# RWKV pair phase: token-shift scaling, decay and gate affines, and key scaling moved from the vector engine to the scalar engine

A Trainium2 kernel in raw Bass, reviewed for correctness before it was run.

## The reference

~~~python
import jax, jax.numpy as jnp
from jax import lax
import numpy as np
D_MODEL = 1024
BATCH = 1
SEQ = 1024
DEPTH = 1
MIX_WIDTH = D_MODEL
CONV_CH = MIX_WIDTH // 2
CONV_GROUPS = 8
CONV_WIDTH = 31
RWKV_HEAD = 64
RWKV_CH = MIX_WIDTH - CONV_CH
RWKV_HEADS = RWKV_CH // RWKV_HEAD
LORA_W = 32
LORA_A = 32
LORA_V = 32
LORA_G = 96
RWKV_IN = 3 * RWKV_CH + LORA_W + LORA_A + LORA_G
IN_COLS = 2 * CONV_CH + RWKV_IN
N_GROUPS = 4
EXPERTS_PER_GROUP = 8
N_EXPERTS = N_GROUPS * EXPERTS_PER_GROUP
TOP_K = 2
EXPERT_FF = 512
MOE_BLOCK = 512
PLE_DIM = 256
NORM_EPS = 1e-6
LN_EPS = 1e-5
GN_EPS = 64e-5
kernel_name = "hymba_conformer_rwkv7_hmoe"
def rms_norm(x, g):
    x32 = x.astype(jnp.float32)
    y = x32 * lax.rsqrt(jnp.mean(x32 * x32, axis=-1, keepdims=True) + NORM_EPS)
    return (y * g.astype(jnp.float32)).astype(x.dtype)
def token_shift(z):
    return jnp.pad(z, ((0, 0), (1, 0), (0, 0)))[:, :-1, :]
def conformer_conv(z, conv_w, conv_b, ln_g, ln_b):
    val, gate = jnp.split(z, 2, axis=-1)
    u = val * jax.nn.sigmoid(gate)
    u = lax.conv_general_dilated(
        u, conv_w[:, None, :].astype(u.dtype), window_strides=(1,),
        padding=[(CONV_WIDTH - 1, 0)],
        dimension_numbers=('NWC', 'WIO', 'NWC'),
        feature_group_count=CONV_CH) + conv_b
    u32 = u.astype(jnp.float32)
    mean = jnp.mean(u32, axis=-1, keepdims=True)
    var = jnp.mean(jnp.square(u32 - mean), axis=-1, keepdims=True)
    un = (u32 - mean) * lax.rsqrt(var + LN_EPS) * ln_g.astype(jnp.float32) + ln_b.astype(jnp.float32)
    return jax.nn.silu(un).astype(z.dtype)
def rwkv7_scan(r, w, k, v, a_vec, b_vec):
    Bb, Ss, H, N = r.shape
    def step(state, inp):
        r_t, w_t, k_t, v_t, a_t, b_t = inp
        sa = jnp.einsum('bhvk,bhk->bhv', state, a_t)
        state = (state * w_t[:, :, None, :]
                 + sa[..., None] * b_t[:, :, None, :]
                 + v_t[..., None] * k_t[:, :, None, :])
        y_t = jnp.einsum('bhvk,bhk->bhv', state, r_t)
        return state, y_t
    xs = tuple(jnp.moveaxis(t, 1, 0) for t in (r, w, k, v, a_vec, b_vec))
    s0 = jnp.zeros((Bb, H, N, N), jnp.float32)
    _, ys = lax.scan(step, s0, xs)
    return jnp.moveaxis(ys, 0, 1)
def rwkv7_time_mix(z, v_first, mu, w0, w2, a0, a2, g2, k_k, k_a, r_k, gn_g, gn_b, vres):
    Bb, Ss, _ = z.shape
    f32 = jnp.float32
    zs = z + (token_shift(z) - z) * mu
    r, k, v, w_lo, a_lo, g_lo = jnp.split(
        zs, [RWKV_CH, 2 * RWKV_CH, 3 * RWKV_CH, 3 * RWKV_CH + LORA_W,
             3 * RWKV_CH + LORA_W + LORA_A], axis=-1)
    w = -jax.nn.softplus(-(w0 + jnp.tanh(w_lo) @ w2)) - 0.5
    decay = jnp.exp(-jnp.exp(w.astype(f32)))
    if vres is None:
        v_first = v
    else:
        v0, v1, v2 = vres
        v = v + (v_first - v) * jax.nn.sigmoid(v0 + (v @ v1) @ v2)
    a = jax.nn.sigmoid(a0 + a_lo @ a2)
    g = jax.nn.sigmoid(g_lo) @ g2
    hs = (Bb, Ss, RWKV_HEADS, RWKV_HEAD)
    kk = (k * k_k).astype(f32).reshape(hs)
    kk = kk / jnp.maximum(jnp.sqrt(jnp.sum(kk * kk, axis=-1, keepdims=True)), 1e-12)
    k = k * (1.0 + (a - 1.0) * k_a)
    r_h = r.astype(f32).reshape(hs)
    k_h = k.astype(f32).reshape(hs)
    v_h = v.astype(f32).reshape(hs)
    a_h = a.astype(f32).reshape(hs)
    y = rwkv7_scan(r_h, decay.reshape(hs), k_h, v_h, -kk, kk * a_h)
    mean = jnp.mean(y, axis=-1, keepdims=True)
    var = jnp.mean(jnp.square(y - mean), axis=-1, keepdims=True)
    y = (y - mean) * lax.rsqrt(var + GN_EPS)
    y = y * gn_g.astype(f32).reshape(RWKV_HEADS, RWKV_HEAD) + gn_b.astype(f32).reshape(RWKV_HEADS, RWKV_HEAD)
    y = y + jnp.sum(r_h * k_h * r_k.astype(f32), axis=-1, keepdims=True) * v_h
    y = y.reshape(Bb, Ss, RWKV_CH).astype(z.dtype) * g
    return y, v_first
def hierarchical_moe(u, wg, bg, we, be, w_gate, w_up, w_down):
    Bb, Ss, D = u.shape
    t = u.reshape(-1, D)
    T = t.shape[0]
    glog = (t @ wg).astype(jnp.float32) + bg.astype(jnp.float32)
    gprob = jax.nn.softmax(glog, axis=-1)
    g_idx = jnp.argmax(glog, axis=-1)
    g_p = jnp.take_along_axis(gprob, g_idx[:, None], axis=1)[:, 0]
    elog_all = jnp.einsum('td,gde->tge', t, we).astype(jnp.float32) + be.astype(jnp.float32)
    elog = jnp.take_along_axis(elog_all, g_idx[:, None, None], axis=1)[:, 0]
    top_v, top_i = lax.top_k(elog, TOP_K)
    gate_w = jax.nn.softmax(top_v, axis=-1) * g_p[:, None]
    e_idx = g_idx[:, None].astype(jnp.int32) * EXPERTS_PER_GROUP + top_i.astype(jnp.int32)
    A = T * TOP_K
    n_blocks = -(-A // MOE_BLOCK) + N_EXPERTS
    P = n_blocks * MOE_BLOCK
    flat_e = e_idx.reshape(-1)
    order = jnp.argsort(flat_e)
    se = flat_e[order]
    tok = (order // TOP_K).astype(jnp.int32)
    gate = gate_w.reshape(-1)[order]
    counts = jnp.zeros((N_EXPERTS,), jnp.int32).at[flat_e].add(1)
    starts = jnp.cumsum(counts) - counts
    pcounts = (counts + MOE_BLOCK - 1) // MOE_BLOCK * MOE_BLOCK
    pend = jnp.cumsum(pcounts)
    pstarts = pend - pcounts
    dest = pstarts[se] + (jnp.arange(A, dtype=jnp.int32) - starts[se])
    buf_tok = jnp.full((P,), T, jnp.int32).at[dest].set(tok)
    buf_gate = jnp.zeros((P,), jnp.float32).at[dest].set(gate)
    blk_e = jnp.minimum(
        jnp.searchsorted(pend, jnp.arange(n_blocks, dtype=jnp.int32) * MOE_BLOCK, side='right'),
        N_EXPERTS - 1)
    t_pad = jnp.concatenate([t, jnp.zeros((1, D), t.dtype)], axis=0)
    xbuf = t_pad[buf_tok].reshape(n_blocks, MOE_BLOCK, D)
    def run_block(args):
        xb, e = args
        hid = jax.nn.silu(xb @ w_gate[e]) * (xb @ w_up[e])
        return hid @ w_down[e]
    ybuf = lax.map(run_block, (xbuf, blk_e)).reshape(P, D)
    ybuf = ybuf * buf_gate[:, None].astype(ybuf.dtype)
    out = jnp.zeros((T + 1, D), t.dtype).at[buf_tok].add(ybuf)[:T]
    return out.reshape(Bb, Ss, D)
def setup_inputs(seed: int = 0) -> dict:
    key = jax.random.key(seed)
    ks = iter(jax.random.split(key, 48))
    def nrm(shape, scale):
        return jax.random.normal(next(ks), shape, jnp.float32) * scale
    def gain(shape):
        return 1.0 + nrm(shape, 0.02)
    L = DEPTH
    Lv = DEPTH - 1
    return {
        "x": nrm((BATCH, SEQ, D_MODEL), 1.0),
        "p": nrm((DEPTH, BATCH, SEQ, PLE_DIM), 1.0),
        "mix_norm": gain((L, D_MODEL)),
        "w_in": nrm((L, D_MODEL, IN_COLS), D_MODEL ** -0.5),
        "conv_w": nrm((L, CONV_WIDTH, CONV_CH), CONV_WIDTH ** -0.5),
        "conv_b": nrm((L, CONV_CH), 0.01),
        "conv_ln_g": gain((L, CONV_CH)),
        "conv_ln_b": nrm((L, CONV_CH), 0.01),
        "rwkv_mu": jax.random.uniform(next(ks), (L, RWKV_IN), jnp.float32),
        "rwkv_w0": -1.5 + nrm((L, RWKV_CH), 0.5),
        "rwkv_w2": nrm((L, LORA_W, RWKV_CH), 0.1),
        "rwkv_a0": nrm((L, RWKV_CH), 0.1),
        "rwkv_a2": nrm((L, LORA_A, RWKV_CH), 0.1),
        "rwkv_g2": nrm((L, LORA_G, RWKV_CH), LORA_G ** -0.5),
        "rwkv_kk": 0.85 + nrm((L, RWKV_CH), 0.02),
        "rwkv_ka": 1.0 + nrm((L, RWKV_CH), 0.02),
        "rwkv_rk": nrm((L, RWKV_HEADS, RWKV_HEAD), 0.1),
        "rwkv_gn_g": gain((L, RWKV_CH)),
        "rwkv_gn_b": nrm((L, RWKV_CH), 0.01),
        "rwkv_v0": nrm((Lv, RWKV_CH), 0.1),
        "rwkv_v1": nrm((Lv, RWKV_CH, LORA_V), RWKV_CH ** -0.5),
        "rwkv_v2": nrm((Lv, LORA_V, RWKV_CH), 0.1),
        "w_out": nrm((L, MIX_WIDTH, D_MODEL), MIX_WIDTH ** -0.5),
        "ffn_norm": gain((L, D_MODEL)),
        "router_group_w": nrm((L, D_MODEL, N_GROUPS), D_MODEL ** -0.5),
        "router_group_b": nrm((L, N_GROUPS), 0.01),
        "router_expert_w": nrm((L, N_GROUPS, D_MODEL, EXPERTS_PER_GROUP), D_MODEL ** -0.5),
        "router_expert_b": nrm((L, N_GROUPS, EXPERTS_PER_GROUP), 0.01),
        "expert_w_gate": nrm((L, N_EXPERTS, D_MODEL, EXPERT_FF), D_MODEL ** -0.5),
        "expert_w_up": nrm((L, N_EXPERTS, D_MODEL, EXPERT_FF), D_MODEL ** -0.5),
        "expert_w_down": nrm((L, N_EXPERTS, EXPERT_FF, D_MODEL), EXPERT_FF ** -0.5),
        "ple_norm": gain((L, D_MODEL)),
        "ple_gate_w": nrm((L, D_MODEL, D_MODEL), D_MODEL ** -0.5),
        "ple_proj_w": nrm((L, PLE_DIM, D_MODEL), PLE_DIM ** -0.5),
        "final_norm": gain((D_MODEL,)),
    }
def reference(x, p, mix_norm, w_in, conv_w, conv_b, conv_ln_g, conv_ln_b,
              rwkv_mu, rwkv_w0, rwkv_w2, rwkv_a0, rwkv_a2, rwkv_g2, rwkv_kk, rwkv_ka,
              rwkv_rk, rwkv_gn_g, rwkv_gn_b, rwkv_v0, rwkv_v1, rwkv_v2, w_out,
              ffn_norm, router_group_w, router_group_b, router_expert_w, router_expert_b,
              expert_w_gate, expert_w_up, expert_w_down, ple_norm, ple_gate_w, ple_proj_w,
              final_norm):
    h = x
    v_first = None
    for i in range(DEPTH):
        u = rms_norm(h, mix_norm[i])
        z = u @ w_in[i]
        z_conv = z[..., :2 * CONV_CH]
        z_rwkv = z[..., 2 * CONV_CH:]
        y_conv = conformer_conv(z_conv, conv_w[i], conv_b[i], conv_ln_g[i], conv_ln_b[i])
        vres = None if i == 0 else (rwkv_v0[i - 1], rwkv_v1[i - 1], rwkv_v2[i - 1])
        y_rwkv, v_first = rwkv7_time_mix(
            z_rwkv, v_first, rwkv_mu[i], rwkv_w0[i], rwkv_w2[i], rwkv_a0[i], rwkv_a2[i],
            rwkv_g2[i], rwkv_kk[i], rwkv_ka[i], rwkv_rk[i], rwkv_gn_g[i], rwkv_gn_b[i], vres)
        h = h + jnp.concatenate([y_conv, y_rwkv], axis=-1) @ w_out[i]
        h = h + hierarchical_moe(rms_norm(h, ffn_norm[i]), router_group_w[i], router_group_b[i],
                                 router_expert_w[i], router_expert_b[i], expert_w_gate[i],
                                 expert_w_up[i], expert_w_down[i])
        gate = jax.nn.sigmoid(rms_norm(h, ple_norm[i]) @ ple_gate_w[i])
        h = h + gate * (p[i] @ ple_proj_w[i])
    return rms_norm(h, final_norm)
_drawn_inputs = setup_inputs
def setup_inputs(seed=0):
    import zlib
    import numpy as np
    out = dict(_drawn_inputs(seed))
    spreads = {}
    factors = {'conv_b': 3.213,
     'conv_ln_g': 3.378,
     'conv_ln_b': 5.113,
     'rwkv_kk': 8.0,
     'rwkv_ka': 4.146,
     'rwkv_gn_g': 3.844,
     'rwkv_gn_b': 8.0,
     'ffn_norm': 2.786,
     'router_group_b': 8.0,
     'router_expert_b': 3.954,
     'ple_norm': 8.0,
     'final_norm': 2.851}
    for name, (base, spread) in spreads.items():
        noise = np.random.default_rng([zlib.crc32(name.encode()), seed]).standard_normal(out[name].shape)
        drawn = base * np.exp(spread * noise) if base else spread * noise
        out[name] = __import__('jax').numpy.asarray(drawn.astype(out[name].dtype))
    for name, factor in factors.items():
        out[name] = (out[name] * factor).astype(out[name].dtype)
    return out
~~~

## The kernel before

This version passed the check below.

Parts that the change does not touch are left out, as marked.

~~~python
from contextlib import ExitStack
import numpy as np
import concourse.bass as bass
from concourse import mybir
F32 = mybir.dt.float32
BF16 = mybir.dt.bfloat16
I32 = mybir.dt.int32
U32 = mybir.dt.uint32
ALU = mybir.AluOpType
ACT = mybir.ActivationFunctionType
AX_X = mybir.AxisListType.X
P = 128
T = 1024
D = 1024
KT = D // P
TT = T // P
HALF = 512
PAIRS = 4
HD = 64
C = 64
NCH = T // C
TAPS = 31
G = 4
EPG = 8
E = G * EPG
FF = 512
BLK = 128
ARENA = 192
OVF = 15
OVF2 = (OVF + 1) // 2
NBLK = E + 2 * OVF2
ZEROS = NBLK + 2 * OVF2
PLE = 256
DECAY = float(np.exp(-0.5)) / 2.0
LEVELS = (2, 4, 8, 16, 32)
_cols = [("mixg", KT), ("mu_r", 4), ("mu_k", 4), ("mu_v", 4), ("w0", 4), ("a0", 4), ("kk", 4), ("ka", 4),
         ("rk", 4), ("gng", 4), ("gnb", 4), ("convb", 4), ("lng", 4), ("lnb", 4), ("convw", 4 * TAPS),
         ("mu_wa", 1), ("mu_g", 1), ("pleg", KT)]
# ... lines 39 to 42 left out
VEC = _n
# ... lines 44 to 50 left out
CST = _n
def constants():
    c = np.zeros((P, CST), np.float32)
    def put(name, a):
        a = np.asarray(a, np.float32)
        c[:a.shape[0], CCOL[name]:CCOL[name] + a.shape[1]] = a
    j = np.arange(P)[:, None] % C
    hj = np.arange(P)[:, None] // C
    t = np.arange(C)[None, :]
    both = lambda m: np.concatenate([m * (hj == 0), m * (hj == 1)], axis=1)
    put("ident", np.eye(P))
    put("istack", j == t)
    put("before", np.arange(P)[:, None] < np.arange(P)[None, :])
    put("ones", np.ones((P, P)))
    put("bones", hj == np.arange(P)[None, :] // C)
    put("sel2", hj == np.arange(2)[None, :])
    c[64:66, CCOL["selT2"]:CCOL["selT2"] + P] = np.arange(2)[:, None] == np.arange(P)[None, :] // C
    put("strict", j < t)
    put("strict2", both(j < t))
    put("incl2", both(j <= t))
    put("first2", both((j // 2 == t // 2) & (j < t)))
    put("levels2", np.concatenate([both((j // (2 * s) == t // (2 * s)) & (j % (2 * s) < s) & (t % (2 * s) >= s))
                                   for s in LEVELS], axis=1))
    put("ebase", np.broadcast_to(BLK * np.arange(E)[None, :], (P, E)))
    put("prefer4", np.broadcast_to(8.0 - np.arange(4)[None, :], (P, 4)))
    put("prefer8", np.broadcast_to(8.0 - np.arange(8)[None, :], (P, 8)))
    put("iotam", np.broadcast_to(np.arange(OVF)[None, :], (P, OVF)))
    return c
class Chain:
    def __init__(self, eng, sem):
        self.eng, self.sem, self.base, self.n = eng, sem, 0, 0
    def link(self, ins):
        self.n += 1
        ins.then_inc(self.sem, 1)
        self.eng.wait_ge(self.sem, self.base + self.n)
    def enter(self, i, per):
        self.outer, self.per = self.base + self.n, per
        self.base, self.n = self.outer + i * per, 0
    def leave(self, count):
        assert self.n == self.per, (self.n, self.per)
        self.base, self.n = self.outer + count * self.per, 0
def program(nc, t):
    with ExitStack() as ctx:
        def sb(name, shape, dt=F32, where=ctx):
            return where.enter_context(nc.sbuf_tensor(name, shape, dt))
        def sem(name):
            return ctx.enter_context(nc.semaphore(name))
        ps = ctx.enter_context(nc.psum_tensor("ps", [P, 8, HALF], F32))
        vec = sb("vec", [P, VEC])
        cst = sb("cst", [P, CST])
        sg_lo = sb("sg_lo", [96, T])
        eps_rms = sb("eps_rms", [P, 1])
        eps_ln = sb("eps_ln", [P, 1])
        eps_gn = sb("eps_gn", [P, 1])
        w0h = sb("w0h", [P, PAIRS])
        a0h = sb("a0h", [P, PAIRS])
        lngh = sb("lngh", [P, PAIRS])
        lnbh = sb("lnbh", [P, PAIRS])
        convwh = sb("convwh", [P, PAIRS * TAPS])
        reset = sb("reset", [P, T], BF16)
        ssq, std, rstd, ssq2, std2, rstd2 = (sb(f"stat{q}", [P, TT]) for q in range(6))
        gate = [sb(f"gate{q}", [P, TT]) for q in range(2)]
        slot = [sb(f"slot{q}", [P, TT], U32) for q in range(2)]
        ctl = sb("ctl", [1, OVF + 1], I32)
        PCH = sb("PCH", [P, NCH, PAIRS])
        def V(name, i=0, n=1, rows=P):
            return vec[0:rows, VCOL[name] + i:VCOL[name] + i + n]
        def VD(name, i):
            return vec[:, bass.ds(i + VCOL[name], 1)]
        def flat(x):
            return x[:, :, :].rearrange("p a c -> p (a c)")
        def flat2(x):
            return x.rearrange("p a b c -> p (a b c)")
        def twice(x):
            return x.unsqueeze(2).to_broadcast([P, PAIRS, 2, C])
        def over_pairs(m):
            return m.unsqueeze(1).to_broadcast([P, PAIRS, C])
        def over_pairs2(m):
            return m.rearrange("p (a c) -> p a c", a=2).unsqueeze(1).to_broadcast([P, PAIRS, 2, C])
        def K(name, n=None, rows=P):
            w = dict(_ccols)[name]
            return cst[0:rows, CCOL[name]:CCOL[name] + (n or w)]
        arena = sb("arena", [P, ARENA * 256])
        class Region:
            def __init__(self, kib):
# ... lines 136 to 151 left out
        wa2 = m.take(P, rows=2 * 32)
        zr, zk, zv = (m.take(T + 1) for _ in range(3))
        zval = m.take(T)
        b_ld = m.take(T)
        b_e1 = m.take(T)
        b_c = m.take(T)
        b_a = m.take(T)
        b_rs = m.take(T)
        b_ks = m.take(T)
        b_t = m.take(T)
        b_kk = m.take(T)
        b_sq = m.take(T)
        lora_nrm = m.take(T)
        lora = lora_nrm[0:64, :]
# ... lines 166 to 168 left out
        yc = m.take(T)
        xin = [zr, zk]
        xn = [zv, zval]
        Yall = pk[:, :, :, 0, :]
        m = Region(80)
# ... lines 174 to 180 left out
        LT = [m.take(PAIRS, C) for b in range(2)]
# ... lines 182 to 185 left out
        S = [S0, S1]
# ... lines 187 to 294 left out
        NL = len(LEVELS)
        block = ctx.enter_context(nc.Block())
        @block.sync
        def _(sp):
# ... lines 299 to 312 left out
            for s in range(2):
                sp.wait_ge(s_zmm[s], 1)
                sp.dma_start(wz[s][:, :], t["w_conv"][s]).then_inc(s_w[s], 16)
            with sp.Fori(0, PAIRS - 1) as j:
                for s in range(2):
                    sp.wait_ge(s_zmm[s], 2 * j + 2)
                    sp.dma_start(wz[s][:, :], t["w_rkv"][3 * j + s]).then_inc(s_w[s], 16)
                sp.wait_ge(s_zmm[0], 2 * j + 3)
                sp.dma_start(wz[0][:, :], t["w_conv"][2 * j + 2]).then_inc(s_w[0], 16)
                sp.wait_ge(s_amm, j + 1)
                sp.dma_start(wa2[:, :], t["wa2"][j + 1]).then_inc(s_wa2, 16)
                sp.wait_ge(s_zmm[1], 2 * j + 3)
                sp.dma_start(wz[1][:, :], t["w_conv"][2 * j + 3]).then_inc(s_w[1], 16)
                sp.wait_ge(s_zmm[2], j + 2)
                sp.dma_start(wz[2][:, :], t["w_rkv"][3 * j + 5]).then_inc(s_w[2], 16)
                sp.wait_ge(s_yc, j + 1)
                sp.dma_start(t["yconv"][j], yc[:, :]).then_inc(s_ycst, 16)
            for s in range(2):
                sp.wait_ge(s_zmm[s], 2 * PAIRS)
                sp.dma_start(wz[s][:, :], t["w_rkv"][3 * (PAIRS - 1) + s]).then_inc(s_w[s], 16)
            sp.wait_ge(s_yc, PAIRS)
# ... lines 334 to 418 left out
        def _(pe):
# ... lines 420 to 431 left out
            def z_tile(s, n, cols=P):
                pe.wait_ge(s_w[s], 16 * (n + 1) if s < 2 else 16 * n)
                if not (isinstance(n, int) and n == 0):
                    pe.wait_ge(s_z[s], n)
                for h in range(2):
                    for k in range(KT):
                        last = pe.matmul(ps[0:cols, 2 * s + h, :], wz[s][:, k * cols:(k + 1) * cols],
                                         uT[:, k, h * HALF:(h + 1) * HALF], start=(k == 0), stop=(k == KT - 1))
                last.then_inc(s_zmm[s], 1)
            z_tile(0, 0, 64)
            z_tile(1, 0, 96)
            pe.wait_ge(s_lora, 2)
            def pair(j, more):
# ... lines 445 to 450 left out
                z_tile(0, 2 * j + 2)
                pe.wait_ge(s_dth, j + 1)
                for h in range(2):
                    last = pe.matmul(ps[:, 6 + h, :], wa2[32:64, :], wl[32:64, h * HALF:(h + 1) * HALF],
# ... lines 455 to 458 left out
                if more:
                    z_tile(0, 2 * j + 3)
                pe.wait_ge(s_sq, j + 1)
                pe.wait_ge(s_ath, j + 1)
                for h in range(2):
                    last = pe.matmul(ps[64:66, 6 + h, :], K("sel2"), b_sq[:, h * HALF:(h + 1) * HALF],
# ... lines 465 to 478 left out
            pe.wait_ge(s_pair, PAIRS + 1)
            pe.wait_ge(s_z[1], 2 * PAIRS + 1)
            pe.wait_ge(s_z[0], 2 * PAIRS + 1)
            def bank(b, q, w):
                return ps[:, 3 * b + q, 0:PAIRS * w].rearrange("p (a w) -> p a w", a=PAIRS)
# ... lines 484 to 747 left out
        def _(act):
            act.sem_inc(s_z[2], 1)
            act.sem_inc(s_y, 2)
            act.wait_ge(s_const, 32)
            act.wait_ge(s_prep, 1)
            mine = Chain(act, s_act)
            with act.Fori(0, TT // 2) as i:
                mine.enter(i, 2)
                for b in range(2):
                    act.wait_ge(s_x[b], 16 * i + 16)
                    col = bass.ds(2 * i + b, 1)
                    mine.link(act.activation(b_e1[:, :], xin[b][:, 0:D], ACT.Square, accum_out=ssq[:, col]))
                    act.activation(std[:, col], ssq[:, col], ACT.Sqrt, scale=1.0 / D, bias=eps_rms[:, :]).then_inc(s_std, 1)
            mine.leave(TT // 2)
            def evac(s, n, out, func, rows=P, **kw):
                act.wait_ge(s_zmm[s], n + 1)
                act.activation(out, ps[0:rows, 2 * s:2 * s + 2, :].rearrange("p a c -> p (a c)"), func,
                               **kw).then_inc(s_z[s], 1)
            evac(0, 0, zr[0:64, 1:T + 1], ACT.Copy, 64)
            evac(1, 0, zk[0:96, 1:T + 1], ACT.Copy, 96)
            act.wait_ge(s_lora, 1)
            act.activation(lora[0:32, :], lora[0:32, :], ACT.Tanh).then_inc(s_lora, 1)
            act.wait_ge(s_glo, 1)
            act.activation(sg_lo[:, :], sg_lo[:, :], ACT.Tanh, scale=0.5).then_inc(s_glo, 1)
            low = ps[:, 6:8, :].rearrange("p a c -> p (a c)")
            def pair(j, more):
                act.wait_ge(s_dmm, j + 1)
                act.wait_ge(s_pair, j + 1)
                act.activation(b_ld[:, :], low, ACT.Tanh, scale=0.5, bias=w0h[:, bass.ds(j, 1)]).then_inc(s_dth, 1)
                evac(0, 2 * j + 2, zr[:, 1:T + 1], ACT.Copy)
                act.wait_ge(s_amm, j + 1)
                act.activation(b_a[:, :], low, ACT.Tanh, scale=0.5, bias=a0h[:, bass.ds(j, 1)]).then_inc(s_ath, 1)
                evac(1, 2 * j + 2, zk[:, 1:T + 1], ACT.Copy)
                evac(2, j + 1, zv[:, 1:T + 1], ACT.Copy)
                act.wait_ge(s_c, 2 * j + 1)
                act.activation(b_e1[:, :], b_c[:, :], ACT.Exp)
                act.wait_ge(s_c, 2 * j + 2)
                act.activation(b_ld[:, :], b_ld[:, :], ACT.Exp)
                act.activation(b_c[:, :], b_c[:, :], ACT.Exp, scale=-1.0).then_inc(s_exp, 1)
                act.wait_ge(s_kkr, j + 1)
                act.activation(b_sq[:, :], b_kk[:, :], ACT.Square).then_inc(s_sq, 1)
                if more:
                    evac(0, 2 * j + 3, zval[:, :], ACT.Copy)
                act.wait_ge(s_ssmm, j + 1)
                act.activation(nrm[:, :], ps[64:66, 6:8, :].rearrange("p a c -> p (a c)"), ACT.Sqrt).then_inc(s_nrm, 1)
                if more:
                    evac(1, 2 * j + 3, b_sq[:, :], ACT.Tanh, scale=0.5)
            evac(0, 1, zval[:, :], ACT.Copy)
            evac(1, 1, b_sq[:, :], ACT.Tanh, scale=0.5)
            with act.Fori(0, PAIRS - 1) as j:
                pair(j, True)
            pair(PAIRS - 1, False)
            def bank(b, q, w):
                return ps[:, 3 * b + q, 0:PAIRS * w]
            def block_diagonal(i, u):
                for b in range(2):
                    for hd in range(2):
                        rows = slice(64 * hd, 64 * hd + 64)
                        for out, kinds in ((bdar[u][b], slice(0, 2)), (bdbkv[b], slice(2, 5))):
                            src = pk[rows, bass.ds(2 * i + b, 1), :, kinds, :].rearrange("p o a k c -> p (o a) k c")
                            out = out.rearrange("p (a k) h c -> p a k h c", a=PAIRS)
                            last = act.activation(out[rows, :, :, hd, :], src, ACT.Copy)
                    last.then_inc(s_bdx[b], 1)
            def y_out(i, b):
                act.wait_ge(s_scan, 8 * i + 4 * b + 4)
                act.activation(Yall[:, bass.ds(2 * i + b, 1), :, :].rearrange("p o a c -> p (o a) c"),
                               ps[:, 6, 0:PAIRS * HD].rearrange("p (a c) -> p a c", a=PAIRS), ACT.Copy).then_inc(s_y, 1)
            def prepare(i, u, scan, more):
                for b in range(2):
                    act.wait_ge(s_turn[b], 3 * i + 1)
                    act.activation(flat(btk[u][b]), bank(b, 2, P), ACT.Copy).then_inc(s_tok[b], 1)
                for b in range(2):
                    act.wait_ge(s_turn[b], 3 * i + 2)
                    act.activation(flat(ktk[u][b]), bank(b, 0, P), ACT.Copy).then_inc(s_tok[b], 1)
                    act.wait_ge(s_turn[b], 3 * i + 3)
                    act.activation(flat(vtk[u][b]), bank(b, 1, HD), ACT.Copy).then_inc(s_tok[b], 1)
                for lv in range(NL):
                    for b in range(2):
                        act.wait_ge(s_xmm[b], NL * i + lv + 1)
                        if lv < NL - 1:
                            act.activation(flat(Xc[b]), bank(b, 0, C), ACT.Copy).then_inc(s_xc[b], 1)
                        for hd in range(2):
                            rows = slice(64 * hd, 64 * hd + 64)
                            last = act.activation(X2[b][rows, :, hd, :],
                                                  ps[rows, 3 * b, 0:PAIRS * C].rearrange("p (a c) -> p a c", a=PAIRS),
                                                  ACT.Copy)
                        last.then_inc(s_x2[b], 1)
                    if scan and lv in (1, 3):
# ... lines 836 to 847 left out
            def y_squares(p):
                act.wait_ge(s_gc, p + 1)
                act.activation(ysq[p % 2][:, :], Yc[p % 2][:, :], ACT.Square).then_inc(s_gsq, 1)
            def y_deviation(p):
                act.wait_ge(s_gv, p + 1)
                act.activation(gst[:, p % 2, 2, :], gst[:, p % 2, 1, :], ACT.Sqrt, scale=1.0 / HD, bias=eps_gn[:, :])\
                    .then_inc(s_gsd, 1)
            y_squares(0)
            for j in range(PAIRS):
                act.wait_ge(s_lnc, j + 1)
                act.activation(squares[j][:, :], yconv[:, j, :], ACT.Square).then_inc(s_lnsq, 1)
            y_deviation(0)
            y_squares(1)
            act.wait_ge(s_lnq, 1)
            act.activation(lnstd[:, :], low, ACT.Sqrt, scale=1.0 / 512, bias=eps_ln[:, :]).then_inc(s_lns, 1)
            for j in range(PAIRS):
                act.wait_ge(s_lnn, j + 1)
                act.activation(yconv[:, j, :], yconv[:, j, :], ACT.Identity, scale=lngh[:, j:j + 1],
                               bias=lnbh[:, j:j + 1]).then_inc(s_lnt, 1)
                act.wait_ge(s_lnt, 2 * j + 1)
                act.activation(squares[j][:, :], yconv[:, j, :], ACT.Tanh).then_inc(s_lnt, 1)
            for p in range(1, PAIRS):
                y_deviation(p)
# ... lines 871 to 875 left out
            def y_tile(n, b):
                act.wait_ge(s_omm, n + 1)
                tok = bass.ds(P * n, P)
                act.activation(yTs[b][:, 0:PAIRS, :], yconv[:, :, tok], ACT.Copy)
                act.activation(yTs[b][:, PAIRS:KT, :], yT[:, :, tok], ACT.Copy).then_inc(s_yts, 1)
            def h_norm(n):
                act.wait_ge(s_h, n + 3)
                mine.link(act.activation(osq[:, :], h[:, bass.ds(n, 1), :].rearrange("p o d -> p (o d)"), ACT.Square,
                                         accum_out=ssq2[:, bass.ds(n, 1)]))
                act.activation(std2[:, bass.ds(n, 1)], ssq2[:, bass.ds(n, 1)], ACT.Sqrt, scale=1.0 / D,
                               bias=eps_rms[:, :]).then_inc(s_sd2, 1)
            def u2_turned(n):
                act.wait_ge(s_t2, n + 1)
                act.activation(flat(u2T), ps[:, 4:6, :].rearrange("p a c -> p (a c)"), ACT.Copy).then_inc(s_u2T, 1)
            y_tile(0, 0)
            y_tile(1, 1)
# ... lines 892 to 917 left out
            def rows_turned(n):
                act.wait_ge(s_xtm, n + 1)
                act.activation(flat(xTs), ps[:, 4:6, :].rearrange("p a c -> p (a c)"), ACT.Copy).then_inc(s_xts, 1)
            def hidden_tanh(n):
                act.wait_ge(s_gu, n + 1)
                act.activation(th[:, :], ps[:, 0, :], ACT.Tanh, scale=0.5).then_inc(s_th, 1)
            def hidden_turned(n):
                act.wait_ge(s_htm, n + 1)
                act.activation(flat(hTs), ps[:, 6, :], ACT.Copy).then_inc(s_hts, 1)
            def rows_out(n, b, q):
                act.wait_ge(s_dn, n + 1)
                act.wait_ge(s_yst[b], 16 * q + 16)
                act.activation(ys[b][:, :], ps[:, 2:4, :].rearrange("p a c -> p (a c)"), ACT.Copy).then_inc(s_ye, 1)
                act.wait_ge(s_ye, n + 2)
                act.dma_start(t["ybuf"][bass.ds(n * BLK, BLK), :], ys[b][:, :]).then_inc(s_yst[b], 16)
# ... lines 933 to 964 left out
            def moe_norm(n, b):
                col = bass.ds(n, 1)
                act.wait_ge(s_hs, 2 * n + 2)
                mine.link(act.activation(oq[b][:, :], hs[b][:, :], ACT.Square, accum_out=ssq[:, col]))
                act.activation(std[:, col], ssq[:, col], ACT.Sqrt, scale=1.0 / D, bias=eps_rms[:, :]).then_inc(s_sd3, 1)
            def embedding_turned(n):
                act.wait_ge(s_ptm, n + 1)
                act.activation(flat(pT), ps[:, 0, 0:PLE], ACT.Copy).then_inc(s_pT, 1)
            def gate_and_out(n, b):
                col = bass.ds(n, 1)
                act.wait_ge(s_plm, n + 1)
                act.activation(th2[b][:, :], ps[:, 2 * b + 2:2 * b + 4, :].rearrange("p a c -> p (a c)"), ACT.Tanh,
                               scale=0.5).then_inc(s_th3, 1)
                act.wait_ge(s_ob, n + 2)
                mine.link(act.activation(oq[b][:, :], ob[b][:, :], ACT.Square, accum_out=ssq2[:, col]))
                act.activation(std2[:, col], ssq2[:, col], ACT.Sqrt, scale=1.0 / D, bias=eps_rms[:, :]).then_inc(s_sd4, 1)
                act.wait_ge(s_of, n + 1)
                act.dma_start(rows_of_out[n], ob[b][:, :]).then_inc(s_out[b], 16)
            moe_norm(0, 0)
            with act.Fori(0, TT // 2 - 1) as i:
                mine.enter(i, 4)
                for b in range(2):
                    embedding_turned(2 * i + b)
                    moe_norm(2 * i + b + 1, 1 - b)
                    gate_and_out(2 * i + b, b)
            mine.leave(TT // 2 - 1)
            embedding_turned(TT - 2)
            moe_norm(TT - 1, 1)
# ... lines 993 to 996 left out
        def _(pool):
# ... lines 998 to 1022 left out
            with pool.Fori(0, NCH // 4) as i:
                own.enter(i, 4)
                prepare(2 * i, 0)
                prepare(2 * i + 1, 1)
            own.leave(NCH // 4)
            pool.wait_ge(s_y, NCH + 2)
            pool.wait_ge(s_s, NCH + 1)
# ... lines 1030 to 1036 left out
                        .then_inc(s_u2c, 1)
            pool.wait_ge(s_slot, 2)
            pool.wait_ge(s_zf, 16 * ZEROS)
            pool.wait_ge(s_u2c, TT + 2)
            for n in range(TT):
                for k in range(2):
                    pool.indirect_dma_start(out=t["xbuf"][:, :], out_offset=bass.IndirectOffsetOnAxis(ap=slot[k][:, n:n + 1], axis=0),
                                            in_=u2[:, n, :], in_offset=None).then_inc(s_sc, 16)
            for b in range(2):
                pool.wait_ge(s_yst[b], 16 * (E // 2 + OVF2 + 1))
            for n in range(TT):
                b = n % 2
                if n >= 2:
                    pool.wait_ge(s_hs, 2 * (n - 2) + 2)
                for k in range(2):
                    pool.indirect_dma_start(out=yg[b][k][:, :], out_offset=None, in_=t["ybuf"][:, :],
                                            in_offset=bass.IndirectOffsetOnAxis(ap=slot[k][:, n:n + 1], axis=0))\
                        .then_inc(s_yg[b], 16)
        @block.vector
        def _(dve):
            own = Chain(dve, s_dve)
            dve.sem_inc(s_uT, 2)
            dve.sem_inc(s_kk, 1)
            dve.sem_inc(s_pair, 1)
            dve.memset(eps_rms[:, :], 1e-6)
            dve.memset(eps_ln[:, :], 1e-5)
            dve.memset(eps_gn[:, :], 64e-5)
            dve.wait_ge(s_const, 32)
            for out, name, n in ((w0h, "w0", 4), (a0h, "a0", 4), (lngh, "lng", 4), (lnbh, "lnb", 4),
                                 (convwh, "convw", PAIRS * TAPS)):
                last = dve.tensor_scalar(out[:, :], V(name, 0, n), 0.5, None, ALU.mult)
            last.then_inc(s_prep, 1)
            with dve.Fori(0, TT // 2) as i:
                own.enter(i, 2)
                for b in range(2):
                    col = bass.ds(2 * i + b, 1)
                    dve.wait_ge(s_std, 2 * i + b + 1)
                    own.link(dve.reciprocal(rstd[:, col], std[:, col]))
                    dve.tensor_scalar(xn[b][:, 0:D], xin[b][:, 0:D], rstd[:, col], None, ALU.mult).then_inc(s_xn, 1)
                for b in range(2):
                    dve.wait_ge(s_xT, 2 * i + b + 1)
                    for q in range(2):
                        gain = V("mixg", 4 * q, 4).unsqueeze(2).to_broadcast([P, 4, P])
                        last = dve.tensor_tensor(uT[:, 4 * q:4 * q + 4, bass.ds(256 * i + P * b, P)],
                                                 ps[:, 2 * b + q, :].rearrange("p (k c) -> p k c", k=4), gain, ALU.mult)
                    last.then_inc(s_uT, 1)
            own.leave(TT // 2)
            for z in (zr, zk, zv):
                last = dve.memset(z[:, 0:1], 0.0)
            own.link(last)
            def shift(z, out, mu, rows=P):
                own.link(dve.tensor_tensor(out, z[0:rows, 0:T], z[0:rows, 1:T + 1], ALU.subtract))
                return dve.scalar_tensor_tensor(out=out, in0=out, scalar=mu, in1=z[0:rows, 1:T + 1],
                                                op0=ALU.mult, op1=ALU.add)
            dve.wait_ge(s_z[0], 1)
            shift(zr, lora[:, :], V("mu_wa", rows=64), 64).then_inc(s_lora, 1)
            dve.wait_ge(s_z[1], 1)
            shift(zk, sg_lo[:, :], V("mu_g", rows=96), 96).then_inc(s_glo, 1)
            dve.wait_ge(s_glo, 2)
            dve.tensor_scalar(sg_lo[:, :], sg_lo[:, :], 0.5, 0.5, ALU.mult, ALU.add).then_inc(s_glo, 1)
            dve.wait_ge(s_pool, 3)
            def chunked(x):
                return x.rearrange("p (n c) -> p n c", c=C)
            def pair(j):
                def packed(kind):
                    return pk[:, :, bass.ds(j, 1), kind, :].rearrange("p n o c -> p n (o c)")
                dve.wait_ge(s_dth, j + 1)
                own.link(dve.tensor_scalar(b_ld[:, :], b_ld[:, :], -DECAY, -DECAY, ALU.mult, ALU.add))
                dve.tensor_tensor_scan(b_c[:, :], reset[:, :], b_ld[:, :], 0.0, ALU.mult, ALU.add).then_inc(s_c, 1)
                dve.wait_ge(s_c, 2 * j + 1)
                dve.tensor_tensor(b_ld[:, :], b_c[:, :], b_ld[:, :], ALU.subtract).then_inc(s_c, 1)
                dve.wait_ge(s_z[0], 2 * j + 3)
                own.link(shift(zr, b_rs[:, :], VD("mu_r", j)))
                dve.wait_ge(s_ath, j + 1)
                own.link(dve.tensor_scalar(b_a[:, :], b_a[:, :], 0.5, 0.5, ALU.mult, ALU.add))
                dve.wait_ge(s_z[1], 2 * j + 3)
                own.link(shift(zk, b_ks[:, :], VD("mu_k", j)))
                dve.tensor_scalar(b_kk[:, :], b_ks[:, :], VD("kk", j), None, ALU.mult).then_inc(s_kkr, 1)
                dve.wait_ge(s_z[2], j + 2)
                own.link(dve.tensor_tensor(b_t[:, :], zv[:, 0:T], zv[:, 1:T + 1], ALU.subtract))
                own.link(dve.scalar_tensor_tensor(out=packed(4), in0=chunked(b_t[:, :]), scalar=VD("mu_v", j),
                                                  in1=chunked(zv[:, 1:T + 1]), op0=ALU.mult, op1=ALU.add))
                own.link(dve.tensor_scalar(b_t[:, :], b_a[:, :], -1.0, VD("ka", j), ALU.add, ALU.mult))
                own.link(dve.scalar_tensor_tensor(out=b_t[:, :], in0=b_t[:, :], scalar=1.0, in1=b_ks[:, :],
                                                  op0=ALU.add, op1=ALU.mult))
                dve.wait_ge(s_exp, j + 1)
                dve.tensor_tensor(packed(1), chunked(b_rs[:, :]), chunked(b_e1[:, :]), ALU.mult)
                dve.tensor_tensor(packed(3), chunked(b_t[:, :]), chunked(b_c[:, :]), ALU.mult)
                dve.tensor_copy(PCH[:, :, bass.ds(j, 1)], chunked(b_e1[:, :])[:, :, C - 1:C])
                dve.wait_ge(s_nrm, j + 1)
                own.link(dve.tensor_scalar(nrm[:, :], nrm[:, :], 1e-12, None, ALU.max))
                dve.reciprocal(nrm[:, :], nrm[:, :]).then_inc(s_rn, 1)
                dve.wait_ge(s_bcmm, j + 1)
                dve.tensor_tensor(b_kk[:, :], b_kk[:, :], ps[:, 6:8, :].rearrange("p a c -> p (a c)"), ALU.mult)\
                    .then_inc(s_kk, 1)
                dve.wait_ge(s_kk, j + 2)
                own.link(dve.tensor_tensor(b_a[:, :], b_kk[:, :], b_a[:, :], ALU.mult))
                dve.tensor_tensor(packed(2), chunked(b_a[:, :]), chunked(b_c[:, :]), ALU.mult)
                dve.scalar_tensor_tensor(out=packed(0), in0=chunked(b_kk[:, :]), scalar=-1.0, in1=chunked(b_ld[:, :]),
                                         op0=ALU.mult, op1=ALU.mult).then_inc(s_pair, 1)
            def conv(j):
                dve.wait_ge(s_z[0], 2 * j + 2)
                dve.wait_ge(s_z[1], 2 * j + 2)
                own.link(dve.scalar_tensor_tensor(out=glu[:, TAPS - 1:TAPS - 1 + T], in0=b_sq[:, :], scalar=1.0,
                                                  in1=zval[:, :], op0=ALU.add, op1=ALU.mult))
                dve.wait_ge(s_ycst, 16 * j + 16)
                def tap(s):
                    return convwh[:, bass.ds(j * TAPS + s, 1)]
                own.link(dve.tensor_scalar(yc[:, :], glu[:, 0:T], tap(0), VD("convb", j), ALU.mult, ALU.add))
                for s in range(1, TAPS):
                    ins = dve.scalar_tensor_tensor(out=yc[:, :], in0=glu[:, s:s + T], scalar=tap(s), in1=yc[:, :],
                                                   op0=ALU.mult, op1=ALU.add)
                    if s < TAPS - 1:
                        own.link(ins)
                ins.then_inc(s_yc, 1)
            conv(0)
            with dve.Fori(0, PAIRS - 1) as j:
                own.enter(j, 43)
                pair(j)
                conv(j + 1)
            own.leave(PAIRS - 1)
            pair(PAIRS - 1)
            dve.wait_ge(s_ycst, 16 * (PAIRS + 1))
            def bank(b, q, w):
                return ps[:, 3 * b + q, 0:PAIRS * w].rearrange("p (a w) -> p a w", a=PAIRS)
            def scan_r(i, b):
                dve.wait_ge(s_scan, 8 * i + 4 * b + 1)
                dve.tensor_copy(flat(R), ps[:, 6, 0:256]).then_inc(s_ru, 1)
            def scan_u(i, b):
                dve.wait_ge(s_scan, 8 * i + 4 * b + 2)
                dve.tensor_copy(flat(U), ps[:, 6, 256:512]).then_inc(s_ru, 1)
            def scan_s(i, b):
                dve.wait_ge(s_scan, 8 * i + 4 * b + 3)
                own.link(dve.tensor_tensor(flat(Stmp), ps[:, 7, 0:256], flat(S[b]), ALU.add))
                decay = PCH[:, bass.ds(2 * i + b, 1), :].rearrange("p o a -> p (o a)").unsqueeze(2)\
                    .to_broadcast([P, PAIRS, HD])
                dve.tensor_tensor(S[1 - b][:, :, :], Stmp[:, :, :], decay, ALU.mult).then_inc(s_s, 1)
            def prepare(i, u, scan):
                def step(f, b):
                    if scan:
                        f(i - 1, b)
                for b in range(2):
# ... lines 1179 to 1207 left out
            with dve.Fori(0, NCH // 4 - 1) as i:
                own.enter(i, 4)
                prepare(2 * i + 1, 1, True)
                prepare(2 * i + 2, 0, True)
            own.leave(NCH // 4 - 1)
            prepare(NCH // 2 - 1, 1, True)
            for b in range(2):
                for f in (scan_r, scan_u, scan_s):
                    f(NCH // 2 - 1, b)
            low = ps[:, 6:8, :].rearrange("p a c -> p (a c)")
            banks = lambda q: ps[:, q:q + 2, :].rearrange("p a c -> p (a c)")
            one = lambda p, kind: pk[:, :, p, kind, :]
            wide = lambda x: x.unsqueeze(2).to_broadcast([x.shape[0], NCH, HD])
            def centre(p):
                q, yv = p % 2, Yall[:, :, p, :]
                own.link(dve.tensor_reduce(gst[:, q, 0, :], yv, AX_X, ALU.add))
                own.link(dve.tensor_scalar(gst[:, q, 0, :], gst[:, q, 0, :], -1.0 / HD, None, ALU.mult))
                dve.tensor_tensor(chunked(Yc[q][:, :]), yv, wide(gst[:, q, 0, :]), ALU.add).then_inc(s_gc, 1)
                dve.tensor_scalar(bonesrk[q][:, :], K("bones"), V("rk", p), None, ALU.mult)
                dve.tensor_tensor(chunked(bonus[q][:, :]), one(p, 1), one(p, 3), ALU.mult).then_inc(s_gp, 1)
            def normalise(p):
                q = p % 2
                dve.wait_ge(s_gsq, p + 1)
                dve.tensor_reduce(gst[:, q, 1, :], chunked(ysq[q][:, :]), AX_X, ALU.add).then_inc(s_gv, 1)
                dve.wait_ge(s_gsd, p + 1)
                own.link(dve.reciprocal(gst[:, q, 3, :], gst[:, q, 2, :]))
                dve.wait_ge(s_gc, p + 1)
                for h2 in range(2):
                    rows = slice(64 * h2, 64 * h2 + 64)
                    last = dve.tensor_tensor(Ybd[q][rows, :, h2, :], chunked(Yc[q][rows, :]), wide(gst[rows, q, 3, :]),
                                             ALU.mult)
                last.then_inc(s_gy, 1)
# ... lines 1240 to 1317 left out
            first_max(gl, G, gmax, gl1, og, K("prefer4"))
            dve.tensor_tensor(gl2[:, :, :], gl, bc(gmax, G), ALU.subtract).then_inc(s_rte, 1)
            four = lambda x: x.rearrange("p t (g e) -> p t g e", g=G)
            by_group = og.unsqueeze(3).to_broadcast([P, TT, G, EPG])
# ... lines 1322 to 1327 left out
            first_max(e2nd, EPG, m2, ew, o2, K("prefer8"))
            dve.tensor_tensor(dm[:, :], m2[:, :], m1[:, :], ALU.subtract).then_inc(s_rte, 1)
            dve.tensor_tensor(four(O1), by_group, by_expert(o1), ALU.mult)
            own.link(dve.tensor_tensor(four(O2), by_group, by_expert(o2), ALU.mult))
# ... lines 1332 to 1397 left out
            def add_experts(n, b, i):
# ... lines 1399 to 1407 left out
                own.link(dve.reciprocal(rstd[:, col], std[:, col]))
                dve.tensor_scalar(ns[b][:, :], hs[b][:, :], rstd[:, col], None, ALU.mult).then_inc(s_ns, 1)
            def turned(n):
                dve.wait_ge(s_ntm, n + 1)
# ... lines 1412 to 1441 left out
def kernel(**inputs):
# ... lines 1443 to 1482 left out
    t = {k: nc.dram_tensor("in_" + k, v.shape, mybir.dt.from_np(v.dtype), kind="ExternalInput").ap() for k, v in arrays.items()}
    t["out"] = nc.dram_tensor("out", (T, D), F32, kind="ExternalOutput").ap()
    t["yconv"] = nc.dram_tensor("dr_yconv", (PAIRS, P, T), F32, kind="Internal").ap()
    t["xbuf"] = nc.dram_tensor("dr_xbuf", (NBLK * BLK, D), F32, kind="Internal").ap()
    t["ybuf"] = nc.dram_tensor("dr_ybuf", (NBLK * BLK, D), F32, kind="Internal").ap()
# ... lines 1488 to 1491 left out
~~~

## The change

The vector engine is the busy engine in the per-pair projection phase, so several elementwise passes move to the scalar engine. Token shift is rewritten as `z_prev*mu + z*(1-mu)`. The scalar engine evacuates each PSUM tile twice, once plain and once scaled by a precomputed `omu = 1 - mu`, and the vector engine finishes with one fused op. The affine steps after the decay and `a` tanh, and the `kk` scaling, also become scalar-engine activations, which shortens the vector chain from 43 to 37 links a trip.

~~~diff
--- before.py
+++ after.py
@@ -98,8 +98,11 @@
         ps = ctx.enter_context(nc.psum_tensor("ps", [P, 8, HALF], F32))
         vec = sb("vec", [P, VEC])
         cst = sb("cst", [P, CST])
         sg_lo = sb("sg_lo", [96, T])
+        omu = sb("omu", [P, 3 * PAIRS])
+        ndecay = sb("ndecay", [P, 1])
+        half = sb("half", [P, 1])
         eps_rms = sb("eps_rms", [P, 1])
         eps_ln = sb("eps_ln", [P, 1])
         eps_gn = sb("eps_gn", [P, 1])
         w0h = sb("w0h", [P, PAIRS])
@@ -769,24 +772,32 @@
             act.activation(lora[0:32, :], lora[0:32, :], ACT.Tanh).then_inc(s_lora, 1)
             act.wait_ge(s_glo, 1)
             act.activation(sg_lo[:, :], sg_lo[:, :], ACT.Tanh, scale=0.5).then_inc(s_glo, 1)
             low = ps[:, 6:8, :].rearrange("p a c -> p (a c)")
+            def evac_shift(s, n, z, out, q, j):
+                act.wait_ge(s_zmm[s], n + 1)
+                z_ps = ps[:, 2 * s:2 * s + 2, :].rearrange("p a c -> p (a c)")
+                act.activation(z[:, 1:T + 1], z_ps, ACT.Copy)
+                act.activation(out[:, :], z_ps, ACT.Copy, scale=omu[:, bass.ds(j + q * PAIRS, 1)]).then_inc(s_z[s], 1)
             def pair(j, more):
                 act.wait_ge(s_dmm, j + 1)
                 act.wait_ge(s_pair, j + 1)
-                act.activation(b_ld[:, :], low, ACT.Tanh, scale=0.5, bias=w0h[:, bass.ds(j, 1)]).then_inc(s_dth, 1)
-                evac(0, 2 * j + 2, zr[:, 1:T + 1], ACT.Copy)
+                mine.link(act.activation(b_ld[:, :], low, ACT.Tanh, scale=0.5, bias=w0h[:, bass.ds(j, 1)]))
+                act.activation(b_ld[:, :], b_ld[:, :], ACT.Identity, scale=-DECAY, bias=ndecay[:, :]).then_inc(s_dth, 1)
+                evac_shift(0, 2 * j + 2, zr, b_rs, 0, j)
                 act.wait_ge(s_amm, j + 1)
-                act.activation(b_a[:, :], low, ACT.Tanh, scale=0.5, bias=a0h[:, bass.ds(j, 1)]).then_inc(s_ath, 1)
-                evac(1, 2 * j + 2, zk[:, 1:T + 1], ACT.Copy)
-                evac(2, j + 1, zv[:, 1:T + 1], ACT.Copy)
+                mine.link(act.activation(b_a[:, :], low, ACT.Tanh, scale=0.5, bias=a0h[:, bass.ds(j, 1)]))
+                act.activation(b_a[:, :], b_a[:, :], ACT.Identity, scale=0.5, bias=half[:, :]).then_inc(s_ath, 1)
+                evac_shift(1, 2 * j + 2, zk, b_ks, 1, j)
+                evac_shift(2, j + 1, zv, b_t, 2, j)
                 act.wait_ge(s_c, 2 * j + 1)
                 act.activation(b_e1[:, :], b_c[:, :], ACT.Exp)
                 act.wait_ge(s_c, 2 * j + 2)
                 act.activation(b_ld[:, :], b_ld[:, :], ACT.Exp)
                 act.activation(b_c[:, :], b_c[:, :], ACT.Exp, scale=-1.0).then_inc(s_exp, 1)
                 act.wait_ge(s_kkr, j + 1)
-                act.activation(b_sq[:, :], b_kk[:, :], ACT.Square).then_inc(s_sq, 1)
+                act.activation(b_kk[:, :], b_ks[:, :], ACT.Copy, scale=VD("kk", j))
+                act.activation(b_sq[:, :], b_ks[:, :], ACT.Square, scale=VD("kk", j)).then_inc(s_sq, 1)
                 if more:
                     evac(0, 2 * j + 3, zval[:, :], ACT.Copy)
                 act.wait_ge(s_ssmm, j + 1)
                 act.activation(nrm[:, :], ps[64:66, 6:8, :].rearrange("p a c -> p (a c)"), ACT.Sqrt).then_inc(s_nrm, 1)
@@ -794,9 +805,11 @@
                     evac(1, 2 * j + 3, b_sq[:, :], ACT.Tanh, scale=0.5)
             evac(0, 1, zval[:, :], ACT.Copy)
             evac(1, 1, b_sq[:, :], ACT.Tanh, scale=0.5)
             with act.Fori(0, PAIRS - 1) as j:
+                mine.enter(j, 2)
                 pair(j, True)
+            mine.leave(PAIRS - 1)
             pair(PAIRS - 1, False)
             def bank(b, q, w):
                 return ps[:, 3 * b + q, 0:PAIRS * w]
             def block_diagonal(i, u):
@@ -1057,15 +1070,18 @@
             own = Chain(dve, s_dve)
             dve.sem_inc(s_uT, 2)
             dve.sem_inc(s_kk, 1)
             dve.sem_inc(s_pair, 1)
+            dve.memset(ndecay[:, :], -DECAY)
+            dve.memset(half[:, :], 0.5)
             dve.memset(eps_rms[:, :], 1e-6)
             dve.memset(eps_ln[:, :], 1e-5)
             dve.memset(eps_gn[:, :], 64e-5)
             dve.wait_ge(s_const, 32)
             for out, name, n in ((w0h, "w0", 4), (a0h, "a0", 4), (lngh, "lng", 4), (lnbh, "lnb", 4),
                                  (convwh, "convw", PAIRS * TAPS)):
-                last = dve.tensor_scalar(out[:, :], V(name, 0, n), 0.5, None, ALU.mult)
+                dve.tensor_scalar(out[:, :], V(name, 0, n), 0.5, None, ALU.mult)
+            last = dve.tensor_scalar(omu[:, :], V("mu_r", 0, 3 * PAIRS), -1.0, 1.0, ALU.mult, ALU.add)
             last.then_inc(s_prep, 1)
             with dve.Fori(0, TT // 2) as i:
                 own.enter(i, 2)
                 for b in range(2):
@@ -1100,23 +1116,22 @@
             def pair(j):
                 def packed(kind):
                     return pk[:, :, bass.ds(j, 1), kind, :].rearrange("p n o c -> p n (o c)")
                 dve.wait_ge(s_dth, j + 1)
-                own.link(dve.tensor_scalar(b_ld[:, :], b_ld[:, :], -DECAY, -DECAY, ALU.mult, ALU.add))
                 dve.tensor_tensor_scan(b_c[:, :], reset[:, :], b_ld[:, :], 0.0, ALU.mult, ALU.add).then_inc(s_c, 1)
                 dve.wait_ge(s_c, 2 * j + 1)
                 dve.tensor_tensor(b_ld[:, :], b_c[:, :], b_ld[:, :], ALU.subtract).then_inc(s_c, 1)
                 dve.wait_ge(s_z[0], 2 * j + 3)
-                own.link(shift(zr, b_rs[:, :], VD("mu_r", j)))
+                own.link(dve.scalar_tensor_tensor(out=b_rs[:, :], in0=zr[:, 0:T], scalar=VD("mu_r", j), in1=b_rs[:, :],
+                                                  op0=ALU.mult, op1=ALU.add))
                 dve.wait_ge(s_ath, j + 1)
-                own.link(dve.tensor_scalar(b_a[:, :], b_a[:, :], 0.5, 0.5, ALU.mult, ALU.add))
                 dve.wait_ge(s_z[1], 2 * j + 3)
-                own.link(shift(zk, b_ks[:, :], VD("mu_k", j)))
-                dve.tensor_scalar(b_kk[:, :], b_ks[:, :], VD("kk", j), None, ALU.mult).then_inc(s_kkr, 1)
+                dve.scalar_tensor_tensor(out=b_ks[:, :], in0=zk[:, 0:T], scalar=VD("mu_k", j), in1=b_ks[:, :],
+                                         op0=ALU.mult, op1=ALU.add).then_inc(s_kkr, 1)
+                dve.wait_ge(s_kkr, j + 1)
                 dve.wait_ge(s_z[2], j + 2)
-                own.link(dve.tensor_tensor(b_t[:, :], zv[:, 0:T], zv[:, 1:T + 1], ALU.subtract))
-                own.link(dve.scalar_tensor_tensor(out=packed(4), in0=chunked(b_t[:, :]), scalar=VD("mu_v", j),
-                                                  in1=chunked(zv[:, 1:T + 1]), op0=ALU.mult, op1=ALU.add))
+                own.link(dve.scalar_tensor_tensor(out=packed(4), in0=chunked(zv[:, 0:T]), scalar=VD("mu_v", j),
+                                                  in1=chunked(b_t[:, :]), op0=ALU.mult, op1=ALU.add))
                 own.link(dve.tensor_scalar(b_t[:, :], b_a[:, :], -1.0, VD("ka", j), ALU.add, ALU.mult))
                 own.link(dve.scalar_tensor_tensor(out=b_t[:, :], in0=b_t[:, :], scalar=1.0, in1=b_ks[:, :],
                                                   op0=ALU.add, op1=ALU.mult))
                 dve.wait_ge(s_exp, j + 1)
@@ -1150,9 +1165,9 @@
                         own.link(ins)
                 ins.then_inc(s_yc, 1)
             conv(0)
             with dve.Fori(0, PAIRS - 1) as j:
-                own.enter(j, 43)
+                own.enter(j, 37)
                 pair(j)
                 conv(j + 1)
             own.leave(PAIRS - 1)
             pair(PAIRS - 1)
~~~

## The check

The check is the build for the chip, then a run in the instruction-level simulator with its race detector on. The run must end, and the outputs must be finite and agree with the reference within bounds. The ways it can end:

A. it passes
B. a data race: two accesses to the same memory (SBUF, PSUM or DRAM) that nothing orders, a PSUM bank conflict among them
C. a semaphore race: a wait that different increments can meet, or an increment or clear that is not ordered with a wait and can change what the wait sees
D. deadlock or hang: instructions wait on each other for ever, whether the build finds the cycle, the simulator stops, or the run times out
E. NaN or inf turns up in an output or on the way
F. wrong values: finite, but they differ from the reference by more than the check allows
G. a read of memory that was never written or still holds another tile's data, or an access out of bounds
H. the build refuses the kernel: no space, an operand or instruction that the hardware rules do not allow, or a check of the builder such as low-precision accumulation
I. the chip stops the program with an error

## The review, before the run

**Buffers with a new writer.** `b_rs`, `b_ks`, `b_t` and `b_kk` were written by the vector engine alone, and the scalar engine now writes them too.

- Reuse across trips: the vector engine last reads them inside `pair(j-1)`, whose final instruction increments `s_pair`. With the initial `sem_inc(s_pair, 1)` that makes j+1, and ACT's `pair(j)` opens with `act.wait_ge(s_pair, j + 1)`. No write can overtake those reads.
- ACT now fills `b_rs`, `b_ks` and `b_t` while the vector engine may still be in `conv(j)`. `conv` names only `b_sq`, `zval`, `glu`, `yc` and weights. The definition of `glu` is not shown. Its leading zeros must survive all trips, so it cannot share these buffers.
- `b_rs` and `b_ks` are read by the vector engine after `s_z[0] >= 2j+3` and `s_z[1] >= 2j+3`. The increment sits on the second activation of `evac_shift`, so both writes are covered.
- `b_t` is read after `s_z[2] >= j+2`. It is overwritten only after the linked `packed(4)` op.
- `b_kk` is written after `s_kkr >= j+1`, with no increment of its own. The next activation increments `s_sq`, and PE, `s_ssmm`, `s_nrm`, `s_rn` and `s_bcmm` follow before the vector engine multiplies `b_kk`. The old code already let a later increment cover an earlier activation (`b_e1` under `s_exp`).
- `b_sq` still holds the conv gate at the start of `pair(j)`. It is overwritten after `s_kkr`, which the vector engine raises after `conv(j)`.
- Next phase: ACT's last accesses precede `s_nrm`, which the vector engine awaits before its last `s_pair`. Engines gated on that value are ordered.

**Read-after-write on one engine.** The Trainium skill's VectorE page says that such a dependency needs a semaphore.

- On ACT, tanh then Identity on `b_ld` and `b_a` is joined by `mine.link`. `evac_shift` reads PSUM twice and never reads `z`. Square reads `b_ks`, not the fresh `b_kk`.
- On the vector engine, the updated `b_ks` is guarded by `dve.wait_ge(s_kkr, j + 1)`. `b_rs` is linked.

**Counts.**

- Vector links in `pair`: `b_rs`, `packed(4)`, two on `b_t`, `nrm` max, `b_a`, so 6. `conv`: 1 + 1 + 29 = 31. The total of 37 matches `own.enter(j, 37)`.
- ACT links in `pair`: 2, matching `mine.enter(j, 2)`. The peeled last pair adds 2 to `n`, and the next `enter` absorbs them.
- `s_dth`, `s_ath`, `s_sq`, `s_kkr` and each `s_z` still get one increment per use.

**PSUM.** PE reuses banks 0–5 only after `s_z`, which now follows the second read. It reuses banks 6–7 after `s_dth` and `s_ath`, which come later than the PSUM reads. No bank gains an unordered access.

**Deadlock.** ACT's cross-engine waits keep their order. The vector engine raises `s_kkr` before waiting on `s_exp`, and ACT raises `s_exp` before waiting on `s_kkr`. No cycle is added.

**Initialisation.** `ndecay` and `half` are set before the `omu` op that increments `s_prep`. ACT waits on `s_prep` and on `s_const`, which covers its reads of `vec`. The `w0h` and `convwh` writes precede the increment in queue order, as before.

**Numerics and indices.** `mu_r`, `mu_k` and `mu_v` are adjacent, four columns each, so `V("mu_r", 0, 12)` and column `j + 4q` agree. Column 0 of `z` stays zero. `-DECAY*tanh - DECAY` and `0.5*tanh + 0.5` are unchanged. Only fp32 rounding differs.

**Least trusted: the build.** The arena takes 196608 bytes per partition. The other visible tensors, rounded to 32 bytes, take about 15744, for 212352. The new ones add 64 + 32 + 32 = 128, giving 212480. The Trainium skill's SBUF page gives about 208 KiB usable, or 212992, so roughly 500 bytes remain before any builder constants. Hidden allocations could matter, but the increase is tiny.

The other build question is `ACT.Copy` and `ACT.Square` with a dynamic `[P,1]` scale. The skill's ScalarE page allows scale as a per-partition pointer. The code already uses a dynamic `bias` and a static pointer `scale`. Copy gets no pointer bias.

A 0.84, B 0.04, C 0.01, D 0.015, E 0.005, F 0.02, G 0.01, H 0.055, I 0.005

Forecast: A

## The result

The version passed the check.

## Which parts matter

Each of these was run through the same check:

- the change without its part at lines 773 to 781 (from `def pair(j, more):`) of the kernel before: was refused by the build ("AssertionError: (0, 2) /   line 1496, in kernel: program(nc, t) /   line 750, in program: @block.scalar")
- the change without its part at lines 788 to 799 (from `act.activation(b_sq[:, :], b_kk[:, :], ACT.Square).then_inc(s_sq, 1)`) of the kernel before: read memory that it had not written, or went out of bounds ("RuntimeError: Attempt to read data for sbuf tensor arena (id: 33) accessed memory that's uninitialized")
- the change without its part at lines 1109 to 1154 (from `own.link(shift(zr, b_rs[:, :], VD("mu_r", j)))`) of the kernel before: was refused by the build ("AssertionError: (42, 43) /   line 1503, in kernel: program(nc, t) /   line 1068, in program: @block.vector")

## Why

The change passed: the pair phase stayed ordered, counted and numerically equal within the check's bounds after several passes changed engines.

**Chain counts.** A `Chain` wait inside `Fori` needs the trip's base, and `leave` asserts that the links per trip equal the declared number.

- Vector engine: 43 links before and 37 now. The six removed are one on `b_ld`, one in each of the three shifts, the outer link on `b_ks`, and one on `b_a`.
- Scalar engine: two links a trip. Eight were used in the norm loop, so trip j waits for 9+2j and 10+2j, and the peeled pair waits for 15 and 16.

Two partial runs confirm this. With the vector part from line 1109 undone, the `b_ld` link was still gone but 43 was declared again, giving `(42, 43)`. With the scalar part at 773 to 781 undone, `mine.enter(j, 2)` found no links, giving `(0, 2)`.

Keeping the two links but leaving out both `mine.enter` and `mine.leave` would meet no assert. The waits would then stay at trip 0's values and order nothing in later trips (not run alone).

**Tanh followed by an affine, in place.** `mine.link(act.activation(b_ld[:, :], low, ACT.Tanh, ...` waits for completion before Identity reads `b_ld`, and `b_a` is handled the same way. `s_dth` and `s_ath` sit on the second instruction, so the vector engine sees the finished value. PE, which waits on them before reusing banks 6 and 7, comes after the PSUM reads. Dropping the link would leave a read-after-write on one engine with no wait (not run).

**Two reads of each PSUM tile.** In `evac_shift` the only increment, `.then_inc(s_z[s], 1)`, is on the scaled copy, the later of the two. It releases the banks to PE and both buffers to the vector engine. On the first copy, it would have allowed an early overwrite and an early read of `out` (not run). The scaled copy reads `z_ps`, not `z`, so the pair has no dependency of its own.

**`b_kk` and `b_sq`.** The vector engine no longer writes the raw `b_kk`. It raises `s_kkr` on `b_ks`, after which ACT runs `act.activation(b_kk[:, :], b_ks[:, :], ACT.Copy, scale=VD("kk", j))` and squares from `b_ks` as well. The vector engine multiplies `b_kk` only after `s_nrm` and `s_bcmm`, both of which follow that copy.

With lines 788 to 799 undone, nothing fills `b_kk` before Square reads it in trip 0, and the run reported uninitialized memory in `arena`. That part also removed `mine.enter` and `mine.leave`. The message does not name the instruction, but the missing `b_kk` write explains it without the counts.

**Reuse across trips.** ACT opens each pair with `act.wait_ge(s_pair, j + 1)`. With the initial increment, this means that all j earlier pairs are done. Their reads of `b_rs`, `b_ks`, `b_t` and `b_kk` precede that increment. Inside a trip, `packed(4)` is linked before `b_t` is overwritten.

**Numbers.** Apart from rounding, `z + (prev - z)*mu` equals `prev*mu + z*(1 - mu)`. `omu` takes twelve columns from `mu_r`, and `_cols` lists `mu_r`, `mu_k` and `mu_v` together, so `j + q * PAIRS` selects the right column. A `_cols` that separated or swapped those three could give finite wrong values (not run). `omu`, `ndecay` and `half` are all issued by the time `s_prep` rises.

**Not settled.** Two partial runs stopped in the build and say nothing about data order. No run removes a single wait. `dve.wait_ge(s_kkr, j + 1)` may be redundant, since the linked `packed(4)` follows in the same queue before the vector engine reads `b_ks` again. The error margin and any speed gain are not shown.

## On a chip

No chip run is shown, so nothing settles whether the chip applies a `[P, 1]` scale to `ACT.Copy` as the simulator did, or whether moving this work saves time. The Trainium skill's ScalarE page supports per-partition scale operands in general, and its activation-table page says that scale pointers work the same whichever table is read, but also that Copy gets its own operand handling in the compiler back end.

## The review in hindsight

The forecast was right. Three steps decided it. The review recounted the links ("The total of 37 matches `own.enter(j, 37)`", and 2 for the scalar engine). It paired each changed same-engine read-after-write with its link or wait. It also followed `b_kk` through `s_sq`, `s_nrm` and `s_bcmm` to its reader. The pass and the partial runs bear out the counts and the new source of `b_kk`.

The place it trusted least, the build, accepted the kernel, so the new tensors fit and the dynamic scale operands were allowed. Its byte sum was an estimate from the visible tensors, and the pass does not confirm the figure.

No real flaw stands out. The argument that `glu` cannot share the newly written buffers was inferred from how `glu` is used, because its allocation is left out; the clean race-detector run supports it.

## What to carry to other kernels

When passes move between engines, recount every per-trip constant on both engines. Here undoing one part of the change alone gave `(42, 43)` for a vector-engine part and `(0, 2)` for a scalar-engine part at build time. For each buffer whose writer moved, check that a wait orders the new writer before every reader, and after the last reads of the old contents. A reader left on the old source met uninitialized memory. When one evacuation becomes two reads, check that the releasing increment sits on the later one.
